# A change to a kernel

A Trainium2 kernel in Tile for eight cores. Each change is traced through the code before it is run; then its result is given, and at the end why.

## The inputs

From the reference program:

~~~python
D_MODEL = 1024
BATCH = 1
SEQ = 2048
DEPTH = 1
MIX_WIDTH = D_MODEL
ATT_WIDTH = MIX_WIDTH // 2
POOL_WIDTH = MIX_WIDTH - ATT_WIDTH
HEAD_DIM = 64
N_Q_HEADS = ATT_WIDTH // HEAD_DIM
N_KV_HEADS = 2
Q_PER_KV = N_Q_HEADS // N_KV_HEADS
KV_WIDTH = N_KV_HEADS * HEAD_DIM
Q_BLOCK = 128
GRID_W = 64
AXIS_ROPE_DIM = HEAD_DIM // 2
ROPE_THETA = 10000.0
POOL_WINDOWS = (2, 4, 8, 16)
N_POOL_GROUPS = len(POOL_WINDOWS)
POOL_GROUP_DIM = POOL_WIDTH // N_POOL_GROUPS
IN_PROJ_WIDTH = ATT_WIDTH + 2 * KV_WIDTH + POOL_WIDTH
D_FF = 2816
CONV_W = 3
N_MOD = 6
EPS = 1e-6
kernel_name = "hybrid_gqa_pool_convffn_adaln_block"
_drawn_inputs = setup_float32
def setup_float32(seed: int = 0) -> dict:
    key = jax.random.key(0)
    ks = jax.random.split(key, 16)
    f32 = jnp.float32
    nrm = lambda k, shape, s: jax.random.normal(k, shape, f32) * s
    return {
        "x": nrm(ks[0], (BATCH, SEQ, D_MODEL), 1.0),
        "c": nrm(ks[1], (BATCH, D_MODEL), 1.0),
        "w_ada": nrm(ks[2], (DEPTH, D_MODEL, N_MOD * D_MODEL), 0.5 * D_MODEL ** -0.5),
        "b_ada": nrm(ks[3], (DEPTH, N_MOD * D_MODEL), 0.01),
        "norm1_g": 1.0 + nrm(ks[4], (DEPTH, D_MODEL), 0.02),
        "w_in": nrm(ks[5], (DEPTH, D_MODEL, IN_PROJ_WIDTH), D_MODEL ** -0.5),
        "q_norm_g": 1.0 + nrm(ks[6], (DEPTH, HEAD_DIM), 0.02),
        "k_norm_g": 1.0 + nrm(ks[7], (DEPTH, HEAD_DIM), 0.02),
        "w_pool": nrm(ks[8], (DEPTH, N_POOL_GROUPS, POOL_GROUP_DIM, POOL_GROUP_DIM), POOL_GROUP_DIM ** -0.5),
        "pool_scale": 1.0 + nrm(ks[9], (DEPTH, POOL_WIDTH), 0.1),
        "w_out": nrm(ks[10], (DEPTH, MIX_WIDTH, D_MODEL), MIX_WIDTH ** -0.5),
        "norm2_g": 1.0 + nrm(ks[11], (DEPTH, D_MODEL), 0.02),
        "w_up": nrm(ks[12], (DEPTH, D_MODEL, 2 * D_FF), D_MODEL ** -0.5),
        "conv_w": nrm(ks[13], (DEPTH, CONV_W, 2 * D_FF), CONV_W ** -0.5),
        "conv_b": nrm(ks[14], (DEPTH, 2 * D_FF), 0.01),
        "w_down": nrm(ks[15], (DEPTH, D_FF, D_MODEL), D_FF ** -0.5),
    }
def setup_float32(seed=0):
    import zlib
    import numpy as np
    out = dict(_drawn_inputs(seed))
    spreads = {}
    factors = {'b_ada': 5.252,
     'norm1_g': 8.0,
     'q_norm_g': 8.0,
     'k_norm_g': 8.0,
     'pool_scale': 2.97,
     'norm2_g': 8.0,
     'conv_b': 34.441}
    for name, (base, spread) in spreads.items():
        noise = np.random.default_rng([zlib.crc32(name.encode()), seed]).standard_normal(out[name].shape)
        drawn = base * np.exp(spread * noise) if base else spread * noise
        out[name] = __import__('jax').numpy.asarray(drawn.astype(out[name].dtype))
    for name, factor in factors.items():
        out[name] = (out[name] * factor).astype(out[name].dtype)
    return out
def setup_inputs():
    return {k: jnp.asarray(v).astype(jnp.bfloat16) for k, v in setup_float32(0).items()}
~~~

## The kernel

This version passes the check below. Parts that the changes do not touch are left out, as marked.

~~~python
import numpy as np
import concourse.bass as bass
from concourse import mybir
from concourse.libnrt import PhysicalAddress, get_dma_mask_from_physical, logical_to_physical_core_id
F32 = mybir.dt.float32
BF = mybir.dt.bfloat16
FH = mybir.dt.float16
ACT = mybir.ActivationFunctionType
ALU = mybir.AluOpType
AX = mybir.AxisListType
NC = 8
T = 2048
D = 1024
TL = T // NC
KC = D // 128
DFF = 2816
MF = DFF // 128
EPS = 1e-6
GRP = [list(range(NC))]
WINS = (2, 4, 8, 16)
MA = 16
WARM = 17
MSC = 128.0
MSC2 = float(np.array([MSC, MSC], np.float16).view(np.float32)[0])
def input_shard_spec():
    sh = ("core_a", "core_b", "hbm")
    return {"c": (None, sh), "w_ada": (None, sh, None)}
ORDER = list(range(0, 64)) + list(range(192, 256)) + list(range(64, 192))
# ... lines 29 to 57 left out
def kernel(tc, ins, outs):
# ... lines 59 to 65 left out
    def after(inst, prev):
        tc.add_manual_dep(inst.ins, prev.ins.name, sync_dep, reason="order of loads")
        return inst
    with (
        tc.sbuf_pool(name="c", bufs=1) as cp,
        tc.sbuf_pool(name="xw", bufs=1, reuse_waits="tile") as xp,
        tc.sbuf_pool(name="uw", bufs=1, reuse_waits="tile") as up_,
    ):
# ... lines 74 to 76 left out
        pp_cm = tc.psum_pool(name="ps", bufs=1, reuse_waits="tile")
# ... lines 78 to 80 left out
        def banks(first, n=1, names="ps"):
            turn = [0]
            def tile(name=names, dt=F32):
                turn[0] += 1
                b = first[(turn[0] - 1) % len(first)]
                return pp.tile([128, n * (512 if dt == F32 else 1024)], dt, name=name, offset=b * 2048)
            return tile
        psA, psB, psV, psT = banks((0, 2), 2), banks((4, 5)), banks((6,)), banks((7,))
        turns = [7, 4, 5]
        def psR(name, dt=F32, hold=False):
            b = turns.pop(0)
            if not hold:
                turns.append(b)
            t = pp.tile([128, 512 if dt == F32 else 1024], dt, name=name, offset=b * 2048)
            return (t, b) if hold else t
        psL = banks((1, 3))
        psX, psP = banks((0, 2)), banks((1, 3, 4, 5))
        psU = banks((0, 2, 6, 7, 1, 3, 4, 5))
        mk = ep.tile([128, TL], FH, name="mk")
        mva = ep.tile([128, 2, 2, 65], BF, name="mva")
        KA = xp.tile([128, NC, 2, TL], FH, name="KA", offset=32768)
        VA = ep.tile([128, NC, 260], BF, name="VA")
        qA = [ep.tile([128, 4, 2, 128], FH, name=f"qA{t}") for t in range(2)]
        zt = [ep.tile([128, 128], FH, name=f"z{i}") for i in range(2)]
        hx = cp.tile([128, 10, 16], BF, name="hx")
        mhalf = cp.tile([128, 8], F32, name="mhalf")
        ut = [up_.tile([128, 512], FH, name=f"ut{i}", offset=53504 + i * 1024) for i in range(3)]
        bandh = up_.tile([128, 4, 128], FH, name="bandh", offset=61440)
        def constants():
            nc.vector.memset(ut[2][:], 0.0)
            nc.vector.memset(bandh[:], 0.0)
            nc.vector.memset(mhalf[:], -0.5)
            nc.vector.memset(mva[:], 1.0)
            for t in range(2):
                nc.vector.memset(qA[t][64:128, :, 0, :], 0.0)
                nc.vector.memset(qA[t][0:64, :, 1, :], 0.0)
                nc.vector.memset(zt[t][:], 0.0)
                nc.vector.memset(hx[:, 9 * t, :], 0.0)
        ORDERED = {mybir.EngineType.PE, mybir.EngineType.Activation, mybir.EngineType.DVE, mybir.EngineType.Pool}
# ... lines 120 to 122 left out
        one = cp.tile([128, 1], F32, name="one")
        nc.vector.memset(one[:], 1.0)
        warm = cp.tile([128, 1], F32, name="warm")
        nc.scalar.activation(warm[:], one[:], ACT.Exp)
        constants()
        c_sb = cp.tile([128, 1], BF, name="c_sb")
        nc.sync.dma_start(out=c_sb[:], in_=ins["c"][:, :].rearrange("o p -> p o"))
        wa = xp.tile([128, 6 * D], BF, name="wa", offset=0)
        nc.sync.dma_start(out=wa[:, 0 : 2 * D], in_=ins["w_ada"][0, :, 0 : 2 * D])
        xt = [cp.tile([128, D], BF, name=f"xt{i}") for i in range(2)]
        xh = cp.tile([16, D], BF, name="xh")
        tab = cp.tile([128, 384], F32, name="tab")
# ... lines 135 to 145 left out
        r1 = cp.tile([68, 128], BF, name="r1")
        r2 = cp.tile([128, 128], BF, name="r2")
        r3 = cp.tile([48, 128], BF, name="r3")
        gqk = cp.tile([128, 2, 64], BF, name="gqk")
# ... lines 150 to 157 left out
        wi = xp.tile([128, KC, 1280], BF, name="wi", offset=12288)
        wiv = ins["w_in"][0].rearrange("(k p) n -> p k n", p=128)
        ce = cp.tile([128, 1], F32, name="ce")
        nc.scalar.activation(ce[:], c_sb[:], ACT.Exp, scale=-1.0)
        nc.vector.tensor_scalar(ce[:], ce[:], 1e38, 1.0, ALU.min, ALU.add)
        cr = cp.tile([128, 1], F32, name="cr")
        nc.vector.reciprocal(cr[:], ce[:])
        ca = cp.tile([128, 1], FH, name="ca")
        nc.vector.tensor_mul(ca[:], c_sb[:], cr[:])
        mods = cp.tile([128, 48], F32, name="mods")
        ptl = cp.tile([128, 48], F32, name="ptl")
        pta = [cp.tile([128, NC, 16], F32, name="pta0"), cp.tile([128, NC, 32], F32, name="pta1")]
        def ada_mm(i):
            lo, hi = ((0, 16), (16, 48))[i]
            ps = psV("ada")
            for t in range(lo, hi):
                nc.tensor.matmul(ps[:, t : t + 1], lhsT=wa[:, t * 128 : (t + 1) * 128], rhs=ca[:], start=True, stop=True)
            return nc.scalar.copy(ptl[:, lo:hi], ps[:, lo:hi])
        def ada_ag(i):
            lo, hi = ((0, 16), (16, 48))[i]
            cm = tc.collective(replica_groups=GRP, shared_outs=[pta[i][:]], sems=1)
            cc = cm.__enter__()
            inc = cc.remote_dma_broadcast_einops(pta[i][:], ptl[:, lo:hi], remote_sem=cc.sems[0], repeat="R p f -> S p R f")
            trig = cc.last_trigger
            cc.wait_inc(cc.sems[0], inc, acquire=[pta[i][:]])
            return cm, trig
        def ada_sum(i):
            lo, hi = ((0, 16), (16, 48))[i]
            nc.vector.tensor_reduce(mods[:, lo:hi], pta[i][:].rearrange("p r t -> p t r"), AX.X, ALU.add)
            nc.vector.tensor_add(mods[:, lo:hi], mods[:, lo:hi], cols[:, lo:hi])
        cols = cp.tile([128, 68], F32, name="cols")
        cwc = cp.tile([128, 176], F32, name="cwc")
        first = ada_mm(0)
        cc_cm, trig = ada_ag(0)
        for o in (512, 0, 256):
            after(nc.sync.dma_start(out=wi[:, :, o : o + 256], in_=wiv[:, :, o : o + 256]), first if o == 512 else trig)
        after(nc.sync.dma_start(out=wa[:, 2 * D : 6 * D], in_=ins["w_ada"][0, :, 2 * D : 6 * D]), trig)
        nc.vector.memset(KA[64:128, :, 0, :].bitcast(F32), MSC2)
        nc.vector.memset(KA[0:64, :, 1, :].bitcast(F32), MSC2)
        idh = cp.tile([128, 128], FH, name="idh")
        nc.vector.tensor_copy(idh[:], idf)
        idb = cp.tile([128, 128], BF, name="idb")
        nc.vector.tensor_copy(idb[:], idf)
        sel = cp.tile([8, 8, 128], FH, name="sel")
# ... lines 202 to 204 left out
        band = up_.tile([128, 2, 4, TL], FH, name="band", offset=57344)
        wpl = cp.tile([128, 4, 128], BF, name="wpl")
        n1, n2 = cols[:, 48:56], cols[:, 56:64]
        psc, cvb = cols[:, 64:68], cwc[:, 132:176]
        a1 = cp.tile([128, 8], F32, name="a1")
        b1 = mods[:, 0:8]
        if True:
            def rstd_of(ms, name, w=1, parts=128):
                r = ep.tile([128, w], F32, name=name)
                nc.vector.tensor_scalar(r[0:parts], ms, EPS, None, ALU.add)
                nc.gpsimd.tensor_tensor(r[0:parts], r[0:parts], mhalf[0:parts, 0:w], ALU.pow)
                return r
            hT = up_.tile([128, KC, 272], FH, name="hT", offset=49152)
            psx = [psB(f"xT{i}", FH)[:].rearrange("p (k c) -> p k c", k=4) for i in range(2)]
            def norm1(i, xx, p):
                ms = ep.tile([128, 1], F32, name=f"ms{i}")
                sq = ep.tile([128, D], BF, name="sq", bufs=1, tag="sq")
                nc.scalar.activation(sq[0:p], xx[0:p, :], ACT.Square, scale=1.0 / 32, accum_out=ms[0:p])
                return ms
            def norm1_T(i, xx, p, r, out_of):
                xn = ep.tile([128, D], FH, name="xn", bufs=2 if i < 2 else 1, tag="xn" if i < 2 else "xnh")
                nc.vector.tensor_scalar(xn[0:p], xx[0:p, :], r[0:p], None, ALU.mult)
                for k in range(KC):
                    nc.tensor.transpose(out_of(k), xn[0:p, k * 128 : (k + 1) * 128], idh[0:p, 0:p])
                return xn
            wps = psA("warm")
            for i in range(2):
                r = rstd_of(norm1(i, xt[i], 128)[:], f"n1_{i}")
                xn = norm1_T(i, xt[i], 128, r, lambda k: psx[k // 4][:, k % 4, i * 128 : (i + 1) * 128])
                if i == 0:
                    pst = psT("rt", BF)
                    nc.tensor.transpose(pst[:, 0:68], r1[:, :], idb[0:68, 0:68])
                else:
                    nc.vector.tensor_copy(cols[:], pst[:, 0:68])
                for _ in range((5, 7)[i]):
                    nc.tensor.matmul(wps[:, 0:256], lhsT=idh[:], rhs=xn[:, 0:256], start=True, stop=True)
            cc_cm.__exit__(None, None, None)
            rg = cp.tile([128, 2, 2, 2, 64], F32, name="rg")
            gf = cp.tile([128, 2, 64], F32, name="gf")
# ... lines 244 to 267 left out
            def mean_sq(ps, nh, name):
                if ps is not None:
                    nc.scalar.activation(rsq[:, 0 : nh * 64], ps, ACT.Square, scale=0.125)
                ss = ep.tile([128, nh], F32, name=name)
                nc.vector.tensor_reduce(ss[:], rsq[:, 0 : nh * 64].rearrange("p (h d) -> p h d", d=64), AX.X, ALU.add)
                return rstd_of(ss[:], name + "r", nh)
            qp = [ep.tile([128, 512], FH, name=f"qp{t}") for t in range(2)]
            kr = ep.tile([128, 2, 128], FH, name="kr")
            kt1 = ep.tile([128, 2, 128], F32, name="kt1")
            kt2 = ep.tile([128, 2, 128], F32, name="kt2")
            ksq = ep.tile([128, 2, 128], F32, name="ksq")
            kss = ep.tile([128, 4], F32, name="kss")
            rsq = ep.tile([128, 512], F32, name="rsq")
            def q_mm(t, ps, ks):
                for k in ks:
                    nc.tensor.matmul(ps, lhsT=hT[:, k, t * 128 : (t + 1) * 128], rhs=wi[:, k, 0:512], start=k == 0, stop=k == KC - 1)
            def q_rope(t, ps):
                r = mean_sq(None, 8, f"q{t}")
                t1 = ep.tile([128, 512], F32, name="rt1", bufs=1, tag="rt1")
                t2 = ep.tile([128, 512], F32, name="rt2", bufs=1, tag="rt2")
                rope_of(ps, 8, t, 0, t1[:], t2[:])
                nc.vector.tensor_mul(
                    qp[t][:].rearrange("p (j g d) -> p j g d", g=2, d=64), t1[:].rearrange("p (g j d) -> p j g d", g=2, d=64),
                    r[:].rearrange("p (g j) -> p j g", g=2).unsqueeze(3).to_broadcast([128, 4, 2, 64]),
                )
            def q_rope_pool(t, ps):
                q = ep.tile([128, 512], F32, name="q_sb")
                nc.scalar.copy(q[:], ps)
                r = mean_sq(q[:], 8, f"q{t}")
                t1 = ep.tile([128, 512], F32, name="rt1", bufs=1, tag="rt1")
                t2 = ep.tile([128, 512], F32, name="rt2", bufs=1, tag="rt2")
                rope_of(q[:], 8, t, 0, t1[:], t2[:], nc.gpsimd)
                nc.gpsimd.tensor_mul(
                    qp[t][:].rearrange("p (j g d) -> p j g d", g=2, d=64), t1[:].rearrange("p (g j d) -> p j g d", g=2, d=64),
                    r[:].rearrange("p (g j) -> p j g", g=2).unsqueeze(3).to_broadcast([128, 4, 2, 64]),
                )
            def q_T(t):
                pt = (psR if t else psT)("qT", FH)
                for j in range(4):
                    nc.tensor.transpose(pt[:, j * 128 : (j + 1) * 128], qp[t][:, j * 128 : (j + 1) * 128], idh[:])
                ptv = pt[:, 0:512].rearrange("p (j c) -> p j c", j=4)
                nc.vector.tensor_copy(qA[t][0:64, :, 0, :], ptv[0:64])
                nc.vector.tensor_copy(qA[t][64:128, :, 1, :], ptv[64:128])
            pooled = up_.tile([128, 4, TL], BF, name="pooled", offset=63488)
            cat = ep.tile([128, 2, KC, 128], BF, name="cat")
            catT = [cat[:, t] for t in range(2)]
            def pool_in(t, ps, ks):
                for k in ks:
                    nc.tensor.matmul(ps[:, 0:512], lhsT=hT[:, k, t * 128 : (t + 1) * 128], rhs=wi[:, k, 768:1280], start=k == 0, stop=k == KC - 1)
                if ks[-1] == KC - 1:
                    nc.scalar.copy(ut[t][:], ps[:, 0:512])
            uhT = ep.tile([128, 4, 16], FH, name="uhT")
            def pool_halo():
                ps = psR("uh")
                for g in range(4):
                    for k in range(KC):
                        nc.tensor.matmul(ps[:, g * 16 : g * 16 + 16], lhsT=wi[:, k, 768 + g * 128 : 896 + g * 128], rhs=hT[:, k, 256:272], start=k == 0, stop=k == KC - 1)
                nc.scalar.copy(uhT[:], ps[:, 0:64].rearrange("p (g c) -> p g c", g=4))
            def pool_halo_T():
                ps = psR("uhT", FH)
                for g in range(4):
                    nc.tensor.transpose(ps[0:16, g * 128 : (g + 1) * 128], uhT[:, g, :], idh[:])
                nc.scalar.copy(ut[2][0:16, :], ps[0:16, 0:512])
            psum = {}
            def pool_sums(h, ps):
                psum[h] = ps
                for i in range(2):
                    g = 2 * h + i
                    for t in range(2):
                        nc.tensor.matmul(
                            ps[:, i * 256 : (i + 1) * 256], lhsT=ut[t][:, g * 128 : (g + 1) * 128], rhs=band[:, t, g, :],
                            start=i == 0 and t == 0, stop=i == 1 and t == 1, skip_group_check=True,
                        )
            def pool_sums_halo(h):
                ps = psum[h]
                for i in range(2):
                    g = 2 * h + i
                    nc.tensor.matmul(
                        ps[:, i * 256 : i * 256 + 128], lhsT=ut[2][:, g * 128 : (g + 1) * 128], rhs=bandh[:, g, :],
                        start=False, stop=True, skip_group_check=True,
                    )
                nc.scalar.copy(pooled[:, 2 * h : 2 * h + 2, :], ps[:].rearrange("p (g q) -> p g q", g=2))
            def pool_mix(h):
                ps = psR("pmix", F32)
                for i in range(2):
                    g = 2 * h + i
                    nc.tensor.matmul(ps[:, i * 256 : (i + 1) * 256], lhsT=wpl[:, g, :], rhs=pooled[:, g, :], start=True, stop=True)
                for i in range(2):
                    g = 2 * h + i
                    nc.scalar.mul(cat[:, :, 4 + g, :], ps[:, i * 256 : (i + 1) * 256].rearrange("p (t q) -> p t q", t=2), psc[:, g : g + 1])
            def halo_h():
                ht = ep.tile([128, KC, 16], F32, name="ht")
                nc.vector.tensor_mul(ht[:], psh[:].rearrange("p (k c) -> p k c", k=KC)[:, :, 0:16], a1[:].unsqueeze(2).to_broadcast([128, KC, 16]))
                nc.vector.tensor_add(hT[:, :, 256:272], ht[:], b1.unsqueeze(2).to_broadcast([128, KC, 16]))
            msh = norm1(2, xh, 16)
            ada_sum(0)
            nc.vector.scalar_tensor_tensor(a1[:], mods[:, 8:16], 1.0, n1, ALU.add, ALU.mult)
            for k in range(4):
                nc.vector.tensor_scalar(hT[:, k, 0:256], psx[0][:, k, :], a1[:, k : k + 1], b1[:, k : k + 1], ALU.mult, ALU.add)
                nc.scalar.activation(hT[:, k + 4, 0:256], psx[1][:, k, :], ACT.Identity, scale=a1[:, k + 4 : k + 5], bias=b1[:, k + 4 : k + 5])
            kvp = [psV("kv0"), psT("kv1")]
            for i, k in enumerate((0, 4, 1, 5, 2, 6, 3, 7)):
                for t in range(2):
                    nc.tensor.matmul(kvp[t][:, 0:256], lhsT=hT[:, k, t * 128 : (t + 1) * 128], rhs=wi[:, k, 512:768], start=i == 0, stop=i == KC - 1)
            q0 = psA("q0")[:, 0:512]
            q1 = psA("q1")[:, 0:512]
            psh = psB("xTh", FH)
            rh = rstd_of(msh[0:16], "n1_2", 1, 16)
            q_mm(0, q0, range(4))
            norm1_T(2, xh, 16, rh, lambda k: psh[:, k * 128 : k * 128 + 16])
            q_mm(0, q0, range(4, 8))
            cc_cm = tc.collective(replica_groups=GRP, shared_outs=[KA[:], VA[:], pta[1][:]], sems=3)
            cc = cc_cm.__enter__()
            for t in range(2):
                entered = nc.scalar.activation(ksq[:, t, :], kvp[t][:, 0:128], ACT.Square, scale=0.125)
                o = 768 + t * 256
                after(nc.sync.dma_start(out=wi[:, :, o : o + 256], in_=wiv[:, :, o : o + 256]), entered)
            rope_of(kvp[0][:, 0:128], 2, 0, 1, kt1[:, 0, :], kt2[:, 0, :], add=False)
            nc.vector.tensor_reduce(kss[:], ksq[:].rearrange("p t (h d) -> p (t h) d", d=64), AX.X, ALU.add)
            krs = rstd_of(kss[:], "kss_r", 4)
            rope_of(kvp[1][:, 0:128], 2, 1, 1, kt1[:, 1, :], kt2[:, 1, :], add=False)
            nc.vector.tensor_add(kt1[:], kt1[:], kt2[:])
            for t in range(2):
                nc.scalar.copy(mva[:, t, :, 0:64], kvp[t][:, 128:256].rearrange("p (g d) -> p g d", g=2))
            nc.vector.tensor_mul(
                kr[:].rearrange("p t (h d) -> p (t h) d", d=64), kt1[:].rearrange("p t (h d) -> p (t h) d", d=64),
                krs[:].unsqueeze(2).to_broadcast([128, 4, 64]),
            )
            q_mm(1, q1, range(2))
            pt = psT("kT", FH)
            for t in range(2):
                nc.tensor.transpose(pt[:, t * 128 : (t + 1) * 128], kr[:, t, :], idh[:])
            nc.scalar.copy(mk[:], pt[:, 0:256])
            nc.scalar.activation(rsq[:], q0, ACT.Square, scale=0.125)
            i1 = cc.remote_dma_broadcast_einops(KA[0:64, :, 0, :], mk[0:64, :], remote_sem=cc.sems[0], repeat="R p f -> S p R f")
            i1 += cc.remote_dma_broadcast_einops(KA[64:128, :, 1, :], mk[64:128, :], remote_sem=cc.sems[0], repeat="R p f -> S p R f")
            i2 = cc.remote_dma_broadcast_einops(VA[:], mva[:].rearrange("p t g d -> p (t g d)"), remote_sem=cc.sems[1], repeat="R p f -> S p R f")
            q_mm(1, q1, range(2, 8))
            q_rope(0, q0)
            second = ada_mm(1)
            i3 = cc.remote_dma_broadcast_einops(pta[1][:], ptl[:, 16:48], remote_sem=cc.sems[2], repeat="R p f -> S p R f")
            q_rope_pool(1, q1)
            halo_h()
            u0, u1 = psB("u0"), psV("u1")
            pool_in(0, u0, range(8))
            q_T(0)
            nc.gpsimd.tensor_copy(sel[:], idf[0:8, 0:8].unsqueeze(2).to_broadcast([8, 8, 128]))
            cc.wait_inc(cc.sems[0], i1, acquire=[KA[:]])
            cc.wait_inc(cc.sems[1], i2, acquire=[VA[:]])
            cc.wait_inc(cc.sems[2], i3, acquire=[pta[1][:]])
            cc_cm.__exit__(None, None, None)
            chain = [second] * 3
            def load(o, i):
                d = after(nc.sync.dma_start(out=o, in_=i), chain[-3])
                chain.append(d)
            att = [ep.tile([128, 8, 64], BF, name=f"att{t}") for t in range(2)]
            units = [(t, j) for t in range(2) for j in range(4)]
            mxs = {}
            def scores(c):
                u, ch = divmod(c, 4)
                t, j = units[u]
                if ch == 0:
                    mxs[u] = ep.tile([128, 4, 2], F32, name="mx", bufs=2, tag="mx")
                ps = psA("s")[:].rearrange("p (g n) -> p g n", g=2)
                for g in range(2):
                    p = slice(64 * g, 64 * g + 64)
                    nc.tensor.matmul(ps[:, 1 - g, :], lhsT=qA[t][p, j, g, :], rhs=KA[p, 2 * ch : 2 * ch + 2, g, :], start=True, stop=True)
                nc.vector.tensor_reduce(mxs[u][:, ch, :], ps, AX.X, ALU.max)
            def row_max(u):
                m2 = ep.tile([128, 2], F32, name="m2", bufs=2, tag="m2")
                nc.vector.tensor_reduce(m2[:], mxs[u][:].rearrange("p c g -> p g c"), AX.X, ALU.max)
                nc.vector.tensor_scalar(zt[u % 2][:].rearrange("p (a b) -> p a b", a=2)[:, :, 0], m2[:], -1.0 / MSC, None, ALU.mult)
            def max_rows(u):
                t, j = units[u]
                pz = psR("zT", FH)
                nc.tensor.transpose(pz[:, 0:128], zt[u % 2][:], idh[:])
                nc.scalar.copy(qA[t][64:128, j, 0, :], pz[64:128, 0:128])
                nc.scalar.copy(qA[t][0:64, j, 1, :], pz[0:64, 0:128])
            def probs(u, kp):
                t, j = units[u]
                st = psR("st")
                for i in range(4):
                    kk, g = i // 2, i % 2
                    nc.tensor.matmul(
                        st[:, i * 128 : (i + 1) * 128], lhsT=KA[:, kp, g, kk * 128 : (kk + 1) * 128], rhs=qA[t][:, j, g, :],
                        start=True, stop=True,
                    )
                pe = ep.tile([128, 512], BF, name="pe", tag="pe", bufs=7)
                nc.scalar.activation(pe[:], st[:], ACT.Exp)
                return pe
            def values(kp, pe, pv):
                for i in range(4):
                    kk, g = i // 2, i % 2
                    nc.tensor.matmul(
                        pv[:, g * 65 : g * 65 + 65], lhsT=pe[:, i * 128 : (i + 1) * 128],
                        rhs=VA[:, kp, kk * 130 + g * 65 : kk * 130 + g * 65 + 65],
                        start=kp == 0 and i == 0, stop=kp == 7 and i >= 2, skip_group_check=True,
                    )
            def normalise(u, pv):
                t, j = units[u]
                pvv = pv[:, 0:130].rearrange("p (g d) -> p g d", g=2)
                rs = ep.tile([128, 2], F32, name="rs", bufs=2, tag="rs")
                nc.vector.reciprocal(rs[:], pvv[:, :, 64])
                nc.vector.tensor_mul(
                    att[t][:].rearrange("p (g j) d -> p g j d", g=2)[:, :, j, :], pvv[:, :, 0:64],
                    rs[:].unsqueeze(2).to_broadcast([128, 2, 64]),
                )
            def conv_cols():
                pc = psR("ct", BF)
                nc.tensor.transpose(pc[:, 0:128], r2[:, :], idb[:])
                nc.tensor.transpose(pc[:, 128:176], r3[:, :], idb[0:48, 0:48])
                nc.scalar.copy(cwc[:], pc[:, 0:176])
            a2 = ep.tile([128, 8], F32, name="a2")
            b2 = mods[:, 24:32]
            gb = [ep.tile([128, D], FH, name="g1bc"), cp.tile([128, D], FH, name="g2bc")]
            g1b, g2b = gb
            gc = [ep.tile([128, 8], FH, name=f"gc{i}") for i in range(2)]
            gr = ep.tile([8, 2, 128], FH, name="gr")
            def other_mods():
                h = 4
                while h:
                    nc.gpsimd.tensor_add(pta[1][:, 0:h, :], pta[1][:, 0:h, :], pta[1][:, h : 2 * h, :])
                    h //= 2
                nc.gpsimd.tensor_add(mods[:, 16:48], pta[1][:, 0, :], cols[:, 16:48])
                for i, o in ((0, 16), (1, 40)):
                    nc.gpsimd.tensor_copy(gc[i][:], mods[:, o : o + 8])
                nc.gpsimd.tensor_scalar(a2[:], mods[:, 32:40], 1.0, 1.0, ALU.add, ALU.mult)
                nc.gpsimd.tensor_mul(a2[:], a2[:], n2)
            g2d = nc.dram_tensor("g2d", [8, 128], FH)
            def gates_T():
                pg = psR("gT", FH)
                for i in range(2):
                    nc.tensor.transpose(pg[0:8, i * 128 : (i + 1) * 128], gc[i][:], idh[:])
                nc.scalar.copy(gr[:], pg[0:8, 0:256].rearrange("p (i c) -> p i c", i=2))
                load(g2d[:, :], gr[:, 1, :])
                load(g2b[:], g2d[:, :].flatten().unsqueeze(0).to_broadcast([128, D]))
            def gate_bc(i, n):
                ps = psR("gbc", F32)
                for k in range(4):
                    nc.tensor.matmul(ps[:, k * 128 : (k + 1) * 128], lhsT=sel[:, n * 4 + k, :], rhs=gr[:, i, :], start=True, stop=True)
                nc.scalar.copy(gb[i][:, n * 512 : (n + 1) * 512], ps[:])
            x1 = [cp.tile([128, D], FH, name=f"x1_{t}") for t in range(2)]
            h2T = cp.tile([128, KC, 258], BF, name="h2T")
            hm = ep.tile([128, 16], BF, name="hm")
            def att_cols(t, ks, bank=None):
                af = att[t][:].rearrange("p h d -> p (h d)")
                pt = (bank or psR)("attT", BF)
                for i, k in enumerate(ks):
                    nc.tensor.transpose(pt[:, i * 128 : (i + 1) * 128], af[:, k * 128 : (k + 1) * 128], idb[:])
                nc.scalar.copy(catT[t][:, ks[0] : ks[-1] + 1 : ks[1] - ks[0], :], pt[:, 0 : len(ks) * 128].rearrange("p (k c) -> p k c", c=128))
            def mix_part(t, n, ps, ks, last):
                for k in ks:
                    nc.tensor.matmul(ps, lhsT=catT[t][:, k, :], rhs=wo[:, k, n * 512 : (n + 1) * 512], start=t == 0 and k == 4, stop=last and k == ks[-1])
            def fold_gate(n):
                for k in (4, 5, 6, 7, 0, 1, 2, 3):
                    w = wo[:, k, n * 512 : (n + 1) * 512]
                    nc.gpsimd.tensor_mul(w, w, g1b[:, n * 512 : (n + 1) * 512])
            def mix_x(t, n, ps):
                nc.tensor.matmul(ps, lhsT=idb[:], rhs=xt[t][:, n * 512 : (n + 1) * 512], start=True, stop=False)
            def squares(t, n, ps):
                if n == 0:
                    n2r[t] = ep.tile([128, 2], F32, name=f"s2_{t}")
                sq = ep.tile([128, 512], BF, name="sq2", bufs=2, tag="sq2")
                nc.scalar.activation(sq[:], ps, ACT.Square, scale=1.0 / 32, accum_out=n2r[t][:, n : n + 1])
            def squares_pool(n):
                sqs[n] = ep.tile([128, 512], F32, name=f"rt{n + 1}", bufs=1, tag=f"rt{n + 1}")
                xx = x1[0][:, n * 512 : (n + 1) * 512]
                nc.gpsimd.tensor_mul(sqs[n][:], xx, xx)
            sqs = {}
            def sums_dve(n):
                if n == 0:
                    n2r[0] = ep.tile([128, 2], F32, name="s2_0")
                nc.vector.tensor_reduce(n2r[0][:, n : n + 1], sqs[n][:], AX.X, ALU.add)
            def add_x(n, ps):
                sl = slice(n * 512, (n + 1) * 512)
                nc.vector.tensor_add(x1[0][:, sl], ps, xt[0][:, sl])
                turns.append(mixb[n])
            def copy_x1(t, n, ps):
                (nc.scalar.copy if t and n else nc.vector.tensor_copy)(x1[t][:, n * 512 : (n + 1) * 512], ps)
            n2r = {}
            dgs = {}
            def norm2_rstd(t):
                ss = n2r[t]
                s1 = ep.tile([128, 1], F32, name=f"s3_{t}")
                if t == 0:
# ... lines 553 to 555 left out
                    r = s1
                else:
                    nc.vector.tensor_add(s1[:], ss[:, 0:1], ss[:, 1:2])
                    r = rstd_of(s1[:], f"n2_{t}")
                dgs[t] = ep.tile([128, 128], FH, name=f"dg{t}")
                nc.vector.tensor_scalar(dgs[t][:], idh[:], r[:], None, ALU.mult)
            def norm2_T(t, h, ps):
                for i in range(4):
                    k = 4 * h + i
                    nc.tensor.matmul(ps[:, i * 128 : (i + 1) * 128], lhsT=x1[t][:, k * 128 : (k + 1) * 128], rhs=dgs[t][:], start=True, stop=True)
                n2r[t, h] = ps
            def norm2_out(t, ks):
                for k in ks:
                    s = n2r[t, k // 4][:, k % 4 * 128 : k % 4 * 128 + 128]
                    if t == 0:
                        o = h2T[:, k, 1:257].rearrange("p (a b) -> p a b", b=64)[:, 0:4:3, :]
                        nc.vector.tensor_scalar(o, s.rearrange("p (a b) -> p a b", b=64), a2[:, k : k + 1], b2[:, k : k + 1], ALU.mult, ALU.add)
                    elif k >= 4:
                        nc.scalar.activation(h2T[:, k, 65:193], s, ACT.Identity, scale=a2[:, k : k + 1], bias=b2[:, k : k + 1])
                    else:
                        nc.vector.tensor_scalar(h2T[:, k, 65:193], s, a2[:, k : k + 1], b2[:, k : k + 1], ALU.mult, ALU.add)
            def halo():
                nc.vector.tensor_copy(hm[:, 0:8], h2T[:, :, 1])
                nc.vector.tensor_copy(hm[:, 8:16], h2T[:, :, 256])
                with tc.collective(replica_groups=GRP, shared_outs=[hx[:]], sems=1) as cc:
                    inc = cc.remote_dma_broadcast_einops(hx[:, 1:9, :], hm[:], remote_sem=cc.sems[0], repeat="R p f -> S p R f")
                    cc.wait_inc(cc.sems[0], inc, acquire=[hx[:]])
            def halo_in():
                nc.gpsimd.tensor_copy(h2T[:, :, 0], hx[:, bass.ds(pid_p, 1), 8:16].rearrange("p o k -> p (o k)"))
                nc.gpsimd.tensor_copy(h2T[:, :, 257], hx[:, bass.ds(pid_p + 2, 1), 0:8].rearrange("p o k -> p (o k)"))
            mix, mixb = {}, {}
            plan = {}
            pre = {}
            KORD = (0, 4, 1, 5, 2, 6, 3, 7)
            def w_up(m, z, k):
                return wua[m // 2][:, k, z, m % 2 * 128 : m % 2 * 128 + 128] if m < MA else wub[:, k, z, (m - MA) * 128 : (m - MA + 1) * 128]
            def at(slot, f, *args):
                plan.setdefault(slot, []).append((f, args))
            def mix_start(t, n):
                if t == 0:
                    mix[t, n], mixb[n] = psR("mix", F32, True)
                    mix[t, n] = mix[t, n][:]
                else:
                    mix[t, n] = psX("mix")[:]
            at(1, gates_T)
            for n in range(2):
                at(3 + 4 * n, gate_bc, 0, n)
                at(3 + 4 * n, fold_gate, n)
                at(15 + 2 * n, pool_mix, n)
            at(9, q_T, 1)
            at(23, att_cols, 0, (0, 2))
            at(27, conv_cols)
            at(35, att_cols, 0, (1, 3))
            for n in range(2):
                at(39 + 8 * n, mix_start, 0, n)
                for i, ks in enumerate(((4, 5), (6, 7), (0, 1), (2, 3))):
                    at(39 + 8 * n + i, lambda n, ks, i: mix_part(0, n, mix[0, n], ks, i == 3), n, ks, i)
                at(43 + 8 * n, lambda n: add_x(n, mix[0, n]), n)
                at(44 + 8 * n, squares_pool, n)
                at(51 + 2 * n, sums_dve, n)
            at(53, norm2_rstd, 0)
            at(53, att_cols, 1, (0, 2), psL)
            for h in range(2):
                at(56 + 2 * h, lambda h: norm2_T(0, h, psL("h2T")), h)
                for i in range(2):
                    at(56 + 2 * h + i, norm2_out, 0, (4 * h + 2 * i, 4 * h + 2 * i + 1))
            at(60, halo)
            at(61, halo_in)
            for n in range(2):
                at(52 + n, mix_start, 1, n)
                at(52 + n, lambda n: mix_x(1, n, mix[1, n]), n)
                for i, ks in enumerate(((4, 5), (6, 7), (0, 2))):
                    at((54, 55, 56, 59, 61, 64)[2 * i + n], lambda n, ks: mix_part(1, n, mix[1, n], ks, False), n, ks)
            if True:
                load(band[:], band_d[bass.ds(nc.sync.snap(pid * 128), 128), :].rearrange("p (t g q) -> p t g q", t=2, g=4))
                load(bandh[0:16], bandh_d[bass.ds(nc.sync.snap(pid * 16), 16), :].rearrange("p (g q) -> p g q", g=4))
                load(wpl[:], ins["w_pool"][0].rearrange("g c d -> c g d"))
                pool_in(1, u1, range(3))
                scores(0)
                scores(1)
                pool_in(1, u1, range(3, 8))
                scores(2)
                pool_halo()
                scores(3)
                row_max(0)
                pool_sums(0, psV("sums"))
                pool_halo_T()
                scores(4)
                pool_sums(1, psB("sums"))
                scores(5)
                max_rows(0)
                pool_sums_halo(0)
                pool_sums_halo(1)
                other_mods()
                scores(6)
                load(r2[:, :], cwr[0:128, :])
                load(r3[0:4, :], cwr[128:132, :])
                load(r3[4:48, :], rows(ins["conv_b"][0, :]))
                wo = cp.tile([128, KC, D], BF, name="wo")
                wov = ins["w_out"][0].rearrange("(k p) n -> p k n", p=128)
                for k in range(0, KC, 2):
                    load(wo[:, k : k + 2, :], wov[:, k : k + 2, :])
                wuv = ins["w_up"][0].rearrange("(k p) (z n) -> p k z n", p=128, z=2)
                wua = [up_.tile([128, KC, 2, 256], BF, name=f"wua{i}", offset=i * 8192) for i in range(MA // 2)]
                for i in range(MA // 2):
                    for z in range(2):
                        load(wua[i][:, :, z, :], wuv[:, :, z, i * 256 : (i + 1) * 256])
                wdv = ins["w_down"][0].rearrange("(k p) n -> p k n", p=128)
                wd0 = xp.tile([128, 16, D], BF, name="wd0", offset=0)
                for k in range(0, 16, 4):
                    load(wd0[:, k : k + 4, :], wdv[:, k : k + 4, :])
                pes, pvs = {}, {}
                def pv_step(s2):
                    u2, kp2 = divmod(s2, 8)
                    if kp2 == 0:
                        pvs[u2] = psV("pv")
                    values(kp2, pes.pop(s2), pvs[u2])
                for s in range(66):
                    u, kp = divmod(s, 8)
                    if s >= 10 and kp == 2:
                        normalise(u - 1, pvs.pop(u - 1))
                    if kp % 2 == 0 and s + 14 < 64:
                        scores(s // 2 + 7)
                    if kp == 1 and u + 1 < 8:
                        row_max(u + 1)
                    if kp == 5 and u + 1 < 8:
                        max_rows(u + 1)
                    if s < 64:
                        pes[s] = probs(u, kp)
                    if kp == 4 and s < 64:
                        pv_step(s - 4)
                        pv_step(s - 3)
                    if 2 <= s < 66 and kp not in (2, 3):
                        pv_step(s - 2)
                    for f, args in plan.get(s, ()):
                        f(*args)
                todo = [(m, z, k) for m in range(2) for z in range(2) for k in KORD]
                def ahead(n):
                    for m, z, k in todo[:n]:
                        if k == 0:
                            pre[m, z] = psP("pre")
                        ps = pre[m, z]
                        for c in (slice(0, 65), slice(193, 258)):
                            nc.tensor.matmul(ps[:, c], lhsT=w_up(m, z, k), rhs=h2T[:, k, c], start=k == 0 and c.start == 0, stop=k == 7, skip_group_check=True)
                    del todo[:n]
                ahead(9)
                normalise(7, pvs.pop(7))
                att_cols(1, (1, 3))
                ahead(8)
                for n in range(2):
                    mix_part(1, n, mix[1, n], (1, 3), True)
                ahead(15)
                wps = psV("warm")
                for i in range(4):
                    nc.tensor.matmul(wps[:], lhsT=idb[:], rhs=xt[1][:, 0:512], start=True, stop=True)
                squares(1, 0, mix[1, 0])
                copy_x1(1, 0, mix[1, 0])
                squares(1, 1, mix[1, 1])
                copy_x1(1, 1, mix[1, 1])
                norm2_rstd(1)
                for h in range(2):
                    norm2_T(1, h, (psT, psV)[h]("h2T"))
                norm2_out(1, range(KC))
                ms_cm.__exit__(None, None, None)
        ep_cm.__exit__(None, None, None)
        with tc.sbuf_pool(name="late", bufs=1, reuse_waits="tile") as lp:
            wub = lp.tile([128, KC, 2, (MF - MA) * 128], BF, name="wub")
            for z in range(2):
                nc.sync.dma_start(out=wub[:, :, z, :], in_=wuv[:, :, z, MA * 128 :])
            wd1 = xp.tile([128, 6, D], BF, name="wd1", offset=32768)
# ... lines 726 to 728 left out
            aT = lp.tile([128, MF, TL], BF, name="aT")
            halves = {}
            def gated(m):
                gate, val = halves.pop(m)
                sg = lp.tile([128, TL], BF, name="sg", tag="sg", bufs=3)
                nc.scalar.activation(sg[:], gate[:], ACT.Silu)
                nc.gpsimd.tensor_mul(aT[:, m, 0:128].rearrange("p (a b) -> p a b", b=64), ends(sg[:]), ends(val[:]))
                nc.gpsimd.tensor_mul(aT[:, m, 128:256], sg[:, 64:192], val[:, 64:192])
            for m in range(MF):
                pss = [pre.get((m, z)) or psU("u") for z in range(2)]
                res = []
                for z, f in enumerate((m, MF + m)):
                    ps = pss[z]
                    c = slice(65, 193) if (m, z) in pre else slice(0, 258)
                    for k in KORD:
                        nc.tensor.matmul(ps[:, c], lhsT=w_up(m, z, k), rhs=h2T[:, k, c], start=k == 0 and (m, z) not in pre, stop=k == 7, skip_group_check=True)
                    t0 = lp.tile([128, TL], F32, name="t0", tag="t0", bufs=4)
                    cw = lambda i: cwc[:, i * 44 + f : i * 44 + f + 1]
                    nc.scalar.activation(t0[:], ps[:, 1:257], ACT.Identity, scale=cw(1), bias=cvb[:, f : f + 1])
                    nc.vector.scalar_tensor_tensor(t0[:], ps[:, 0:256], cw(0), t0[:], ALU.mult, ALU.add)
                    t2 = lp.tile([128, TL], F32 if z == 0 else BF, name="t2", tag=f"t2{z}", bufs=3)
# ... lines 750 to 756 left out
            evs = [up_.tile([128, NC, w], BF, name=f"ev{i}", offset=i * 8192) for i, (t, c0, w) in enumerate(pieces)]
            ov = out[0].rearrange("(r s) d -> s r d", s=TL)
            with tc.collective(replica_groups=GRP, shared_outs=[e[:] for e in evs], sems=len(pieces)) as cc:
                for i, (t, c0, w) in enumerate(pieces):
# ... lines 761 to 764 left out
                    to = lp.tile([128, 512], F32, name="to", bufs=2, tag="to")
                    nc.vector.tensor_mul(to[:, 0:w], ps[:, 0:w], g2b[:, sl])
                    ob = lp.tile([128, w], BF, name=f"ob{i}")
                    nc.vector.tensor_add(ob[:], to[:, 0:w], x1[t][:, sl])
                    ev = evs[i]
                    for arm in tc.SwitchCoreId([mybir.EngineType.Pool, mybir.EngineType.SP], n=128):
                        rank = arm.logical % NC
                        root = logical_to_physical_core_id(arm.logical - rank, arm.node_id_4)
                        if rank:
# ... lines 774 to 777 left out
                            )
                        else:
                            inc = sum(
                                bin(get_dma_mask_from_physical(logical_to_physical_core_id(arm.logical + r, arm.node_id_4), root)).count("1")
# ... lines 782 to 784 left out
                            cc.wait_inc(cc.sems[i], inc, acquire=[ev[:]])
                            sp = ((0, 64, 0), (64, 128, 192)) if t == 0 else ((0, 128, 64),)
                            for p0, p1, s0 in sp:
                                nc.sync.dma_start(out=ov[s0 : s0 + p1 - p0, 0, sl], in_=ob[p0:p1, :])
# ... lines 789 to 791 left out
~~~

## The check

Each version is built for the chip and then run in the instruction-level simulator with its race detector on. The run must end, and the outputs must be finite and agree with the reference within bounds. A version can fail by a data race, a semaphore race, a deadlock, NaN or inf, wrong values, a read of memory that it has not written, or a refusal by the build. The simulator fills memory that was never written with NaN and refuses most reads of bytes that still belong to an earlier tile. Tile gives a tile its slot at its first write; tiles of one tag take their slots in the order in which the code first writes them, while other ready work may be reordered; a deadlock over slots is found when the kernel is built.

## Change 1, to the kernel above

~~~diff
--- before.py
+++ after.py
@@ -306,8 +306,9 @@
                 for j in range(4):
                     nc.tensor.transpose(pt[:, j * 128 : (j + 1) * 128], qp[t][:, j * 128 : (j + 1) * 128], idh[:])
                 ptv = pt[:, 0:512].rearrange("p (j c) -> p j c", j=4)
-                nc.vector.tensor_copy(qA[t][0:64, :, 0, :], ptv[0:64])
-                nc.vector.tensor_copy(qA[t][64:128, :, 1, :], ptv[64:128])
+                copy = nc.vector.tensor_copy if t else nc.scalar.copy
+                copy(qA[t][0:64, :, 0, :], ptv[0:64])
+                copy(qA[t][64:128, :, 1, :], ptv[64:128])
             pooled = up_.tile([128, 4, TL], BF, name="pooled", offset=63488)
             cat = ep.tile([128, 2, KC, 128], BF, name="cat")
             catT = [cat[:, t] for t in range(2)]
@@ -394,11 +395,11 @@
                 krs[:].unsqueeze(2).to_broadcast([128, 4, 64]),
             )
             q_mm(1, q1, range(2))
+            nc.scalar.activation(rsq[:], q0, ACT.Square, scale=0.125)
             pt = psT("kT", FH)
             for t in range(2):
                 nc.tensor.transpose(pt[:, t * 128 : (t + 1) * 128], kr[:, t, :], idh[:])
             nc.scalar.copy(mk[:], pt[:, 0:256])
-            nc.scalar.activation(rsq[:], q0, ACT.Square, scale=0.125)
             i1 = cc.remote_dma_broadcast_einops(KA[0:64, :, 0, :], mk[0:64, :], remote_sem=cc.sems[0], repeat="R p f -> S p R f")
             i1 += cc.remote_dma_broadcast_einops(KA[64:128, :, 1, :], mk[64:128, :], remote_sem=cc.sems[0], repeat="R p f -> S p R f")
             i2 = cc.remote_dma_broadcast_einops(VA[:], mva[:].rearrange("p t g d -> p (t g d)"), remote_sem=cc.sems[1], repeat="R p f -> S p R f")
@@ -406,11 +407,12 @@
             q_rope(0, q0)
             second = ada_mm(1)
             i3 = cc.remote_dma_broadcast_einops(pta[1][:], ptl[:, 16:48], remote_sem=cc.sems[2], repeat="R p f -> S p R f")
+            u0, u1 = psB("u0"), psV("u1")
+            pool_in(0, u0, range(5))
             q_rope_pool(1, q1)
+            q_T(0)
+            pool_in(0, u0, range(5, 8))
             halo_h()
-            u0, u1 = psB("u0"), psV("u1")
-            pool_in(0, u0, range(8))
-            q_T(0)
             nc.gpsimd.tensor_copy(sel[:], idf[0:8, 0:8].unsqueeze(2).to_broadcast([8, 8, 128]))
             cc.wait_inc(cc.sems[0], i1, acquire=[KA[:]])
             cc.wait_inc(cc.sems[1], i2, acquire=[VA[:]])
@@ -605,7 +607,7 @@
             at(9, q_T, 1)
             at(23, att_cols, 0, (0, 2))
             at(27, conv_cols)
-            at(35, att_cols, 0, (1, 3))
+            at(36, att_cols, 0, (1, 3))
             for n in range(2):
                 at(39 + 8 * n, mix_start, 0, n)
                 for i, ks in enumerate(((4, 5), (6, 7), (0, 1), (2, 3))):
@@ -630,24 +632,23 @@
                 load(band[:], band_d[bass.ds(nc.sync.snap(pid * 128), 128), :].rearrange("p (t g q) -> p t g q", t=2, g=4))
                 load(bandh[0:16], bandh_d[bass.ds(nc.sync.snap(pid * 16), 16), :].rearrange("p (g q) -> p g q", g=4))
                 load(wpl[:], ins["w_pool"][0].rearrange("g c d -> c g d"))
-                pool_in(1, u1, range(3))
                 scores(0)
                 scores(1)
-                pool_in(1, u1, range(3, 8))
+                pool_in(1, u1, range(5))
                 scores(2)
-                pool_halo()
+                pool_in(1, u1, range(5, 8))
                 scores(3)
                 row_max(0)
+                pool_halo()
+                scores(4)
                 pool_sums(0, psV("sums"))
                 pool_halo_T()
-                scores(4)
-                pool_sums(1, psB("sums"))
+                max_rows(0)
                 scores(5)
-                max_rows(0)
                 pool_sums_halo(0)
+                pool_sums(1, psR("sums"))
                 pool_sums_halo(1)
                 other_mods()
-                scores(6)
                 load(r2[:, :], cwr[0:128, :])
                 load(r3[0:4, :], cwr[128:132, :])
                 load(r3[4:48, :], rows(ins["conv_b"][0, :]))
@@ -670,13 +671,15 @@
                     if kp2 == 0:
                         pvs[u2] = psV("pv")
                     values(kp2, pes.pop(s2), pvs[u2])
+                pace = {1: 6, 2: 7, 4: 8, 6: 9, 8: 10, 9: 11, 11: 12, 13: 13}
+                pace.update({2 * (c - 7): c for c in range(14, 32)})
                 for s in range(66):
                     u, kp = divmod(s, 8)
                     if s >= 10 and kp == 2:
                         normalise(u - 1, pvs.pop(u - 1))
-                    if kp % 2 == 0 and s + 14 < 64:
-                        scores(s // 2 + 7)
-                    if kp == 1 and u + 1 < 8:
+                    if s in pace:
+                        scores(pace[s])
+                    if kp == (3 if u == 0 else 2 if u == 1 else 1) and u + 1 < 8:
                         row_max(u + 1)
                     if kp == 5 and u + 1 < 8:
                         max_rows(u + 1)
~~~

### Trace

1. The hunks, in order.
 - `q_T`: the two copies out of `pt` into `qA[t]` go to ScalarE for t=0 and stay on VectorE for t=1.
 - Key part: the Square of `q0` into `rsq` moves ahead of the `kT` transposes and the `mk` copy.
 - Query tail: `u0, u1` are made earlier, `pool_in(0, u0)` splits 0..4 and 5..7, `q_T(0)` comes between them, `halo_h` last.
 - Plan: `att_cols(0, (1, 3))` moves from slot 35 to 36.
 - Prologue: `pool_in(1, u1)` splits 5+3 at other places; `pool_halo`, `pool_sums`, `max_rows(0)` are reordered; the h=1 sums tile comes from `psR` instead of `psB`; `scores(6)` goes.
 - Main loop: `pace` decides the slots of scores 6..31, and `row_max(u + 1)` runs at kp 3, 2 or 1.

2. `q_T(0)` on ScalarE. `pt` is fp16 in PSUM bank 7, `qA[0]` is fp16 in SBUF. ScalarE may read PSUM at any dtype, and the narrow write lands in SBUF, so the Trainium skill's PSUM page (narrow writes are harmful only into PSUM) does not bite. Source and destination both start at partition 0 or both at 64. The halves written are `[0:64, :, 0]` and `[64:128, :, 1]`; `max_rows` writes the opposite halves, and `constants()` zeroed those. No byte gets a new pair of writers.

3. `rsq` order. The Square reads `q0`, whose last matmul is in `q_mm(0, q0, range(4, 8))`, earlier in the code. Could it overwrite a value still wanted? The k statistics use `ksq`, not `rsq`. The first reader is `mean_sq(None, 8, "q0")` inside `q_rope(0, q0)`, still after it. The second write, by `q_rope_pool`, comes after that reader. `mk` is copied later on ScalarE but still before the broadcasts that read it.

4. PSUM for `u0`, `u1`. The `psB` draws are psx0→4, psx1→5, psh→4, u0→5. `psx[1]` was last read when `hT[:, 4..7]` was written, before `kvp`. `psh` in bank 4 is read by `halo_h`, now after all of `pool_in(0)`; bank 5 does not touch it. `psV`: kv0, ada, u1 all in bank 6. `u1` is named after `ada_mm(1)` has written and copied "ada", and its first write is in the prologue.

5. Split accumulation. For `range(5)`, `ks[-1]` is 4, so no copy to `ut[0]`; k=0 carries start. For `range(5, 8)`, `ks[-1]` is 7, stop is set and the copy is made. Between them `q_T(0)` writes bank 7. A transpose clears written-bits only in its own bank, so the open group in bank 5 keeps its bits. The same holds for `u1`: `scores(2)` runs between its parts on banks from `psA` (0..3), not 6.

6. Can the in-order queues form a ring here? TensorE: ada, pool k 0..4, qT transposes, pool k 5..7. The transposes wait for `qp[0]`, made on VectorE by `q_rope(0, q0)`. VectorE then waits for ScalarE's Square of `q`, which waits for `q1`; `q1` ended before ada. ScalarE's order is mk, ada copy, q copy, Square, qA copies, `ut[0]` copy. The qA copies wait only for the transposes. Every arrow points backwards in the code.

7. `halo_h` after `pool_in(0)`: it writes `hT[:, :, 256:272]`, and `pool_in` reads columns up to 255. The reader of 256:272 is `pool_halo`, later.

8. Prologue banks. `turns` starts [7, 4, 5]. uh→7 (former tenant qT, read by ScalarE), uhT→4 (psh, read by `halo_h`), zT→5 (u0, copied into `ut[0]`), sums h=1→7 (uh, copied into `uhT`). Every former tenant has its last read earlier in the code. Sums h=0 takes bank 6, after the `u1` copy to `ut[1]`. Is a sums tile ever revisited after its bank is given on? `pool_sums(1, ...)` is followed directly by `pool_sums_halo(1)`, its last user; the next `psR` tile goes to 4. h=0 is closed before the first "pv" at s=4.

9. Data of the pooling. `pool_sums(0)` needs `ut[0]` and `ut[1]`, both copied earlier. `pool_sums_halo(0)` needs `ut[2][0:16]`, written by `pool_halo_T`, still before it. In each sums bank one start is issued (i=0, t=0); the second half finds clear bits and overwrites, then adds. No transpose targets that bank between sums and halo: for h=0, uhT is in 4, zT is in 5 and `scores(5)` in `psA`.

10. `max_rows(0)` now precedes `scores(5)`. It needs `zt[0]` from `row_max(0)`, which follows scores 0..3. Scores 4 and 5 belong to j=1 and read the query halves, not the shift halves.

11. `pace` by hand: 6→s1, 7→s2, 8→s4, 9→s6, 10→s8, 11→s9, 12→s11, 13→s13, then c→2(c−7): 14→s14, 15→s16, 16→s18, 31→s48. No key repeats and all of 6..31 occur once.
 - `row_max(1)` at s=3 has chunks 4..7 (last at s=2).
 - `row_max(2)` at s=10 has 8..11 (last at s=9).
 - `row_max(3)` at s=17 has 12..15 (last at s=16); `row_max(4)` at s=25 has 16..19 (s=24); `row_max(7)` at s=49 has chunk 31 (s=48).
 In a trip `scores` stands before `row_max`, so every `mx` byte is written before its read.

12. Slots of `mx`, two buffers. Unit 2's first write is at s=4, after `row_max(0)`; unit 3's at s=11, after `row_max(1)` at s=3; unit 4's at s=18, after `row_max(2)` at s=10. `zt`: `row_max(2)` at s=10 rewrites `zt[0]`, read by `max_rows(0)` in the prologue; `row_max(3)` at s=17 rewrites `zt[1]`, read at s=5. `max_rows(1)` at s=5 precedes `probs(1, 0)` at s=8, and `max_rows(2)` at s=13 precedes s=16. Chunk 16 is the first to read `qA[1]`, at s=18, after `q_T(1)` at slot 9.

13. The shifted `psR` rotation. Holds pop one bank at 39 and 47, and `add_x` returns it at 43 and 51, so at least two banks stay in turn whichever is held. The dangerous place is `att_cols(1, (1, 3))` after the loop: a bank occupied by a `pre` tile would give a ring, since `pre` ends only after `norm2_out(1)`. `ahead(9)` creates only two `pre` tiles, banks 1 and 3; bank 4 is first taken in `ahead(8)`, after `att_cols`. So 7, 4 and 5 are all safe there.

14. Slot 36: columns 1 and 3 need j=2 and 3. `normalise(3)` runs at s=34. The first use of `catT[0]` rows 0 and 1 is at slot 41. Last scores are still at s=48, so `psX` at 52 and `psL` at 53 meet the same end of `psA`. `pe` tiles are made and consumed as before, because `pv_step` lines are unchanged. `rope_of` is left out, but its arguments are unchanged.

15. Nothing above is left standing. The riskiest new access is `row_max(1)` on chunks 6 and 7 inside the loop; `pace = {1: 6, 2: 7, ...` with kp 3 closes it, and next the bank 7 sums tile, closed by the copy to `uhT`. The forecast is that the version runs and agrees with the reference, with residual doubt on the unseen ordering lines.

Verdict before the run: it passes the check (chance of passing: 92 in 100).

### Result

The version passed the check.

## Why change 1 passed

A near version deadlocked:

~~~text
concourse.bass_interp.DeadlockException: Deadlock detected!
Tile wd1_1813 (needed by I-1814, InstDMACopy from kernel.py::729) is waiting for a slot of tag 'offset=32768 bytes=12288 bufs=1 align_bytes=32' of pool 'xw' (bufs=1); live tiles on the bytes of that tag's free slots: KA_117.
Tile st_663 (needed by I-664, InstMatmult from kernel.py::453) is waiting for a slot of tag 'offset=8192 bytes=2048 bufs=1 align_bytes=32' of pool 'ps' (bufs=1); all of that tag's slots are held by sums_595.
[cut]
~~~

From that version to this one:

~~~diff
--- before.py
+++ after.py
@@ -600,6 +600,4 @@
                 else:
                     mix[t, n] = psX("mix")[:]
-            at(0, pool_sums_halo, 0)
-            at(1, pool_sums_halo, 1)
             at(1, gates_T)
             for n in range(2):
@@ -647,6 +645,8 @@
                 pool_halo_T()
                 max_rows(0)
-                pool_sums(1, psB("sums"))
                 scores(5)
+                pool_sums_halo(0)
+                pool_sums(1, psR("sums"))
+                pool_sums_halo(1)
                 other_mods()
                 load(r2[:, :], cwr[0:128, :])
~~~

The place most easily broken is the open `"sums"` tile of h=1. It keeps its PSUM bank until its last reader, the `nc.scalar.copy` into `pooled` at the end of `pool_sums_halo(1)`.

The near version took it by `psB("sums")`. The `psB` draws run psx 4 and 5, psh 4, u0 5, sums 4, so the tile sat in bank 4, offset 8192. Its halo waited in the plan: `at(1, pool_sums_halo, 1)`. Meanwhile `psR` dealt uh 7, uhT 4, zT 5, then `st` 7 at s=0 and `st` 4 at s=1. A trip calls `probs` before its plan entries, so the `probs` matmul for bank 4 preceded on TensorE the halo matmuls that must run before the copy that would free it. The message names this: `st_663` at `offset=8192` waits, "all of that tag's slots are held by sums_595". That `st_663` is the s=1 tile is likely. The `wd1_1813` wait on `KA_117` follows, since later readers of `KA` never issue.

Here `pool_sums_halo(1)` directly follows `pool_sums(1, psR("sums"))`. The tile is in bank 7, the next `psR` tile goes to 4, and bank 7 returns only at `gates_T`, after the copy. The kernel before the change also used bank 4, but closed both halos before the loop. The rule comes from the message and the code.

The trace in hindsight. The forecast was right. Step 8 decided it: it followed the `psR` turns 7, 4, 5, 7 and noted that `pool_sums_halo(1)` is the tile's "last user" and comes at once, which is exactly what the near version lacked. Recounted: the `pace` slots, the `row_max` trips, the two `mx` buffers, the `psB` draws and the banks of `ahead(9)` all agree with the code. Step 14 passes over `rope_of`, which is left out, on the ground that its arguments are unchanged. The pass settles the doubt about unseen ordering lines for the simulator only; it settles nothing about a chip.

To carry over. When an accumulation that stays open across other work moves to another place or PSUM bank, walk the bank rotation to the next tile dealt that bank, and check that the closing matmuls come earlier in the TensorE order, and the copy out earlier in the code, than that tile's first write.
